# A change to a kernel

A Trainium2 kernel in raw Bass. Each change is traced through the code before it is run; then its result is given, and at the end why.

## The inputs

From the reference program:

~~~python
D_MODEL = 1024
BATCH = 1
SEQ = 128
DEPTH = 2
DEC_BATCH = 1
DEC_SEQ = 512
PAST_LEN = 128
GRID_W = 64
N_EVEN = (DEPTH + 1) // 2
N_ODD = DEPTH // 2
EPS = 1e-6
D_A = D_MODEL // 2
A_BLOCKS = 8
A_BS = D_A // A_BLOCKS
A_CONV = 4
A_C = 8.0
D_B = D_MODEL // 2
POOL_WINDOWS = (2, 4, 8, 16)
B_GROUPS = len(POOL_WINDOWS)
B_GS = D_B // B_GROUPS
D_C = D_MODEL // 2
C_CONV = 31
HEAD_DIM = 64
N_Q_HEADS = (D_MODEL // 2) // HEAD_DIM
N_KV_HEADS = 2
D_ATT = N_Q_HEADS * HEAD_DIM
D_KV = N_KV_HEADS * HEAD_DIM
Q_BLOCK = 128
ROPE_THETA = 10000.0
D_FF = 2816
N_EXPERTS = 8
TOP_K = 2
D_FF_E = 1408
D_IN_EVEN = 2 * D_A + D_B
D_IN_ODD = 2 * D_C + D_ATT + 2 * D_KV
kernel_name = 'hybrid_diffusion_prefix_trunk_step'
~~~

The reference program's inputs, by name, type and shape:

~~~text
x_prompt: float32 [1, 128, 1024]
x_sample: float32 [1, 512, 1024]
c: float32 [1, 1024]
state_rglru: float32 [1, 1, 2, 512]
cache_k: float32 [1, 1, 128, 2, 64]
cache_v: float32 [1, 1, 128, 2, 64]
c_ctx: float32 [1024]
w_mod: float32 [2, 1024, 6144]
b_mod: float32 [2, 6144]
norm1: float32 [2, 1024]
norm2: float32 [2, 1024]
ev_w_in: float32 [1, 1024, 1536]
a_conv_w: float32 [1, 4, 512]
a_conv_b: float32 [1, 512]
a_w_r: float32 [1, 2, 8, 64, 64]
a_b_r: float32 [1, 2, 512]
a_w_i: float32 [1, 2, 8, 64, 64]
a_b_i: float32 [1, 2, 512]
a_lam: float32 [1, 2, 512]
b_w_pool: float32 [1, 4, 128, 128]
b_scale: float32 [1, 512]
ev_w_out: float32 [1, 1024, 1024]
od_w_in: float32 [1, 1024, 1792]
c_conv_w: float32 [1, 31, 512]
c_conv_b: float32 [1, 512]
c_ln_g: float32 [1, 512]
c_ln_b: float32 [1, 512]
q_norm: float32 [1, 64]
k_norm: float32 [1, 64]
od_w_out: float32 [1, 1024, 1024]
ff_w1: float32 [1, 1024, 2816]
ff_w3: float32 [1, 1024, 2816]
ff_w2: float32 [1, 2816, 1024]
moe_w_router: float32 [1, 1024, 8]
moe_b_router: float32 [1, 8]
moe_w1: float32 [1, 8, 1024, 1408]
moe_w3: float32 [1, 8, 1024, 1408]
moe_w2: float32 [1, 8, 1408, 1024]
norm_f: float32 [1024]
~~~

## The kernel

This version passes the check below. Parts that the changes do not touch are left out, as marked.

~~~python
from contextlib import ExitStack
import numpy as np
import concourse.bass as bass
from concourse import mybir
F32 = mybir.dt.float32
F32R = mybir.dt.float32r
I32 = mybir.dt.int32
U32 = mybir.dt.uint32
ALU = mybir.AluOpType
ACT = mybir.ActivationFunctionType
AX_X = mybir.AxisListType.X
AX_XY = mybir.AxisListType.XY
P = 128
D = 1024
KT = D // P
TP, TS = 128, 512
T = TP + TS
TT = T // P
TH = T // 2
# ... lines 20 to 29 left out
NE = 8
# ... lines 31 to 40 left out
HW, H0 = T + 8, 8
EIN, EOUT, FF, OIN, OOUT, MOE = 0, 6, 10, 50, 57, 61
# ... lines 43 to 61 left out
def taken_before(r):
# ... lines 63 to 65 left out
    for n in range(MOE):
# ... lines 67 to 69 left out
WHOLE = (slice(0, D), slice(D, 2 * D))
# ... lines 71 to 82 left out
IDENT, BEFORE, SWAP = range(3)
def hybrid_trunk_step(nc, a):
    ctx = ExitStack()
    with ctx:
        def sem(name):
            return ctx.enter_context(nc.semaphore(name))
        here = [16512]
        def place(name, shape, dt=F32, at=None):
            size = 4
            for n in shape[1:]:
                size *= n
            off = here[0] if at is None else at
            if at is None:
                here[0] += (size + 31) // 32 * 32
            return nc.alloc_sbuf_tensor_at(name, shape, dt, offset=off)
        xT = place("xT", [P, KT, T])
        at_hh, at_hl = here[0], here[0] + 4 * KT * HW
        h_wide = place("h_wide", [P, 2, KT, HW], F32R)
        h_both = h_wide[:, :, :, H0:HW]
        hh, hl = h_wide[:, 0, :, H0:HW], h_wide[:, 1, :, H0:HW]
# ... lines 103 to 108 left out
        at_spare = here[0]
        wg = place("wg", [P, 16, P])
        acc_ff = place("acc_ff", [P, 2, 2, 256], at=at_spare)
        yf = place("yf", [P, NC, HW], at=at_hh)[:, :, H0:HW]
        ii = place("ii", [P, NC, HW], at=at_hl)[:, :, H0:HW]
        mats = place("mats", [P, 3, P])
        ones = place("ones", [P, P])
# ... lines 116 to 130 left out
        iota8 = place("iota8", [P, NE])
        brow = place("brow", [P, NE])
        tok_id = place("tok_id", [P, TT])
        slots = place("slots", [P, TT, 2], I32)
        ids = place("ids", [P, NE, TT], I32)
        ids_now = place("ids_now", [P, TT], I32)
        slot_w = place("slot_w", [P, NE, TT])
# ... lines 138 to 140 left out
        scratch = here[0]
        xrows = place("xrows", [P, TT, D], at=scratch)
        prow = place("prow", [P, 3, P], at=scratch + 4 * TT * D)
        off = scratch
# ... lines 145 to 160 left out
        top = off
        g_both = place("g_both", [P, 2, JT, T], F32R, at=scratch)
        g_hi, g_lo = g_both[:, 0], g_both[:, 1]
        top = max(top, scratch + 8 * JT * T)
        off = scratch
# ... lines 166 to 196 left out
        top = max(top, off)
        pt = [place("pt0", [P, 5, TS], at=at_hh), place("pt1", [P, 5, TS], at=at_hl)]
        ptp = sin_t.rearrange("p (a c) -> p a c", a=4)
        q_wide = place("q_wide", [P, 4, TS], F32R, at=at_spare)
        q_keep = place("q_keep", [P, TS], F32R, at=at_rows)
        at_qf = scratch + 4 * NC * (656 + 688)
        q_tall = place("q_tall", [P, NC, T], F32R, at=at_qf)
        k_high = [place(f"k_high{e}", [P, T], F32R, at=at_tmp + 4 * PADW * e) for e in range(2)]
        k_low = [place("k_low0", [P, T], F32R, at=at_tmp + 8 * PADW), place("k_low1", [P, T], F32R, at=at_qf + 4 * T * (NC + 1))]
# ... lines 206 to 215 stand in the diff
        ix8 = place("ix8", [P, TT, 8], U32)
        ixf = place("ixf", [P, TT, 2])
# ... lines 218 to 231 stand in the diff
        rows_y4 = place("rows_y4", [P, 4, 4, P], at=at_spare)
        rows_y2 = place("rows_y2", [P, 2, TT, P], at=at_spare)
        yb = tmp[:, 0:4:2, :]
        rows_c = place("rows_c", [P, TT, 2, D], at=scratch)
        norm_row = place("norm_row", [P, D], at=at_hh)
        gate_cols = place("gate_cols", [P, 2, KT, P], at=at_hl)
        z_ms, z_rs = rs[:, 0:TT], rs[:, 8:8 + TT]
        W13_END = 2 * (MOE + N_ITEM * (NE - 1) + N_UP)
        h_dram = nc.dram_tensor("h_rows", (T, D), F32).ap()
        y_dram = nc.dram_tensor("y_rows", (Y_TILES, P, D), F32).ap()
        assert top <= nc.sbuf_usable_end, (top, nc.sbuf_usable_end)
        ps = ctx.enter_context(nc.psum_tensor("ps", [P, 8, 512], F32))
# ... lines 244 to 285 left out
        chain = sem("chain")
# ... lines 287 to 321 left out
        kv_stored = sem("kv_stored")
# ... lines 323 to 350 left out
        r_members = sem("r_members")
        r_ranks = sem("r_ranks")
        r_d = sem("r_d")
        r_exp = sem("r_exp")
# ... lines 355 to 362 stand in the diff
        iota_in = sem("iota_in")
        zeros_set = sem("zeros_set")
        y_zero = sem("y_zero")
        ids_copied = sem("ids_copied")
# ... lines 367 to 384 left out
        ident = mats[:, IDENT, :]
        def sil(h, width=TH):
            return tmp[:, h, 0:width]
        def gf(h, width=TH):
# ... lines 389 to 458 left out
        def _(sp):
# ... lines 460 to 580 left out
            sp.dma_start(norm_row[:, :], a["norm_f"].rearrange("(o c) -> o c", o=1).to_broadcast([P, D])).then_inc(x_in, 16)
# ... lines 582 to 587 left out
        def _(act):
            act.dma_start(mats[:, :, :], a["const_mats"].rearrange("m p c -> p m c")).then_inc(mats_in, 16)
# ... lines 590 to 617 left out
            def split_hi(c, i=0, parts=WHOLE, fine=False, which=(0, 1)):
                n, slot = c + 4 * i, ring_of(c) % 4
                for h in which:
                    act.wait_ge(slot_in[slot][h], 16 * (landed(ring_of(c)) + i))
                    if c >= 2:
                        act.wait_ge(gemm_out, 2 * (n - 2) + (h + 1 if fine else 2))
                    act.activation(hi[c % 2][:, parts[h]], raw[slot][:, parts[h]], ACT.Copy).then_inc(hi_done, 1)
# ... lines 625 to 629 left out
            def mod_row(first, count=1):
                for q in range(first, first + count):
# ... lines 632 to 634 left out
                    act.activation(mrow[:, q % 2, :], ps[0:2, mod_bank(q), 0:256], ACT.Copy).then_inc(mod_rows, 1)
# ... lines 636 to 645 left out
            for g in range(1, 10, 2):
# ... lines 647 to 649 left out
                act.activation(xT[:, 4 * q:4 * q + 4, t * P:(t + 1) * P],
                               ps[:, X_BANKS[g % 3], :].rearrange("p (k c) -> p k c", k=4), ACT.Copy).then_inc(x_kept, 1)
# ... lines 652 to 663 left out
            def shift_hi(i, layer, which):
                act.wait_ge(mod_set, i + 1)
                act.activation(sh_h, mod[:, layer, 24 * which:24 * which + KT, :], ACT.Copy).then_inc(n_shift, 1)
# ... lines 667 to 679 left out
            act.activation(wr_hi[:, :, :], wr_raw[:, :, :], ACT.Copy).then_inc(wr_h, 1)
# ... lines 681 to 695 left out
            for c in range(6):
                split_hi(EIN + c + 2)
# ... lines 698 to 731 left out
            act.activation(sm[0:8, 0:16, :].rearrange("p a b -> p (a b)"), ps[0:8, 2, 0:P], ACT.Copy).then_inc(st_kept, 1)
            for c in range(NC):
                act.wait_ge(e_y, c + 1)
                act.activation(hh[:, c, :], tmp[:, 2 + c % 2, 0:T], ACT.Copy).then_inc(e_yhi, 1)
            for c in range(3):
                split_hi(EOUT + c + 2)
# ... lines 738 to 748 left out
            split_hi(FF + 1)
            root(1)
            def ff13_evac(n, j, f):
# ... lines 752 to 758 left out
                for h in range(2):
                    act.wait_ge(f_gate, at + h + 1)
                    act.activation(g_hi[:, j, h * TH:(h + 1) * TH], gf(h), ACT.Copy).then_inc(f_hi, 1)
# ... lines 762 to 766 left out
            for f in range(2):
                n0 = FF + N_ITEM * f
                for j in range(8):
                    ff13_evac(n0 + j, j, f)
                    split_hi(n0 + j + 2)
                for j in (8, 9):
                    ff13_evac(n0 + j, j, f)
                    split_hi(n0 + j + 2, 0, PART)
                split_hi(n0 + N_UP, 0, DOWN)
                ff13_evac(n0 + JT - 1, JT - 1, f)
                split_hi(n0 + N_UP + 1, 0, DOWN)
                for m in range(KT):
                    if f and m == KT - 1:
                        norm2_hi(m)
                    split_hi(n0 + N_UP + m + 2, 0, DOWN if m < KT - 2 else WHOLE)
# ... lines 782 to 791 left out
            for p in range(7):
                split_hi(OIN + p + 2)
# ... lines 794 to 802 left out
            act.activation(vt[:, 2:6, :], ps[:, 4, 0:512].rearrange("p (a b) -> p a b", a=4), ACT.Copy).then_inc(v_kept, 1)
            for j in range(NC):
                act.wait_ge(o_rope, j + 1)
                act.activation(q_wide[HEADS[1], j, :], qf[HEADS[1], j, TP:T], ACT.Copy).then_inc(q_hi, 1)
                if j:
                    act.wait_ge(q_set, j)
                act.activation(q_keep[HEADS[0], :], qf[HEADS[0], j, TP:T], ACT.Copy).then_inc(q_hi, 1)
                act.wait_ge(q_lo, 2 * j + 2)
                act.activation(q_tall[HEADS[0], j, TP:T], q_keep[HEADS[0], :], ACT.Copy).then_inc(q_set, 1)
            act.wait_ge(o_rope, 5)
            act.wait_ge(v_kept, 2)
            for e in range(2):
                for part in (e, 1 - e):
                    act.activation(k_high[e][HEADS[part], :], kk[HEADS[e], :], ACT.Copy).then_inc(q_hi, 1)
            def kept(s):
# ... lines 818 to 821 left out
                if t == 0:
                    act.activation(ptp[:, h % 2, :], ps[:, 4, 0:P], ACT.Copy).then_inc(a_kept, 1)
                else:
                    act.activation(pt[h % 2][:, :, (t - 1) * P:t * P], ps[:, 4:6, :].rearrange("p a b -> p (a b)")[:, 0:T].rearrange("p (k c) -> p k c", k=5),
                                   ACT.Copy).then_inc(a_kept, 1)
            def normed(s):
                width = P if s % TT == 0 else T
                act.wait_ge(a_sum, s + 1)
                act.activation(pp[:, s % 2, 0:width], pp[:, s % 2, 0:width], ACT.Copy, scale=am[:, 3, s % 2:s % 2 + 1]).then_inc(a_norm, 1)
            def head_hi(h):
                act.wait_ge(a_pv, h + 1)
                r = slice(HD * (h // 4), HD * (h // 4) + HD)
                act.activation(hh[r, 4 + h % 4, 0:TP], ps[r, 7, 0:TP], ACT.Copy)
                act.activation(hh[r, 4 + h % 4, TP:T], ps[r, 6, 0:TS], ACT.Copy).then_inc(a_ohi, 1)
# ... lines 836 to 865 left out
            for c in range(NC):
# ... lines 867 to 869 left out
                elif c == 0:
# ... lines 871 to 874 left out
                act.activation(hh[:, c, :], tmp[:, c % 2, 0:T], ACT.Copy).then_inc(l_hi, 1)
            for c in range(4):
                if c < 2:
                    split_hi(OOUT + c + 2)
            squares(3, lambda k: (evac, 2 * (OOUT + k // 2 + 1)))
            root(3)
            for k in range(KT):
                act.wait_ge(n_t, k + 1)
                for lo_t, hi_t, cond in SEGS:
                    last = act.activation(hf[:, k, lo_t:hi_t], tmp[:, 2 + k % 2, lo_t:hi_t], ACT.Identity, bias=mod[:, 1, 24 + k, cond:cond + 1])
# ... lines 885 to 892 stand in the diff
                act.wait_ge(ht_turned, g + 1)
                act.activation(hrows[:, g // 2, 512 * (g % 2):512 * (g % 2) + 512], ps[:, g % 4, :], ACT.Copy).then_inc(ht_kept, 1)
# ... lines 895 to 906 stand in the diff
            def w13(e, width, halves):
                n0, more, f = MOE + N_ITEM * e, (N_ITEM // 4) * e, 2 + e
                token, early = by_token(width, halves), wide(width, halves) and not by_token(width, halves)
                sil2, gf2 = tmp[:, 0:2, 0:width], tmp[:, 2:4, 0:width]
# ... lines 911 to 930 left out
                def kept_pair(p, h=0):
                    inc = 4 // halves
                    if token:
                        act.wait_ge(gemm_out, 2 * (n0 + (2 * p + 3 if p < JP - 1 else N_UP)))
                        act.activation(g_hi[:, 2 * p:2 * p + 2, 0:P], gated_t(p % 2), ACT.Copy).then_inc(f_hi, 4)
                        return
                    act.wait_ge(evac, 2 * (n0 + 2 * p) + inc * (h + 1))
                    act.activation(g_hi[:, 2 * p:2 * p + 2, h * TH:h * TH + width], gf2, ACT.Copy).then_inc(f_hi, inc)
                def kept_odd(h=0):
                    if token:
                        act.wait_ge(gemm_out, 2 * (n0 + N_UP + 1))
                        act.activation(g_hi[:, JT - 1, 0:P], ps[:, 5, 0:P], ACT.Copy).then_inc(f_hi, 2)
                        return
                    act.wait_ge(evac, 2 * (n0 + JT - 1) + 4 // halves * (h + 1))
                    act.activation(g_hi[:, JT - 1, h * TH:h * TH + width], gf(h, width), ACT.Copy).then_inc(f_hi, 2 // halves)
                def ahead(q, which=(0, 1)):
                    parts = WHOLE if q < JT - 1 else PART if q < N_UP else DOWN_PAIR[(q - N_UP) % 2]
                    split_hi(MOE + q, more, parts, halves == 1, which)
# ... lines 949 to 984 left out
            def gather(e):
                size, before = tables(e)
                def tile(g):
                    act.wait_ge(g_turned, before + g + 1)
                    act.activation(hh[:, :, g * P:(g + 1) * P].rearrange("p (a b) c -> p a b c", a=2),
                                   turned_in(g), ACT.Copy).then_inc(g_hi_kept, 1)
                tiles_of(act, size, tile)
            def w2(e, width, halves, last):
                n0, more = MOE + N_ITEM * e + N_UP, (N_ITEM // 4) * e
                token = by_token(width, halves)
                def kept(q):
# ... lines 996 to 999 left out
                    elif q:
                        act.wait_ge(y_turned, KT * e + 2 * q)
                    for h in range(halves):
                        act.wait_ge(gemm_out, 2 * (n0 + 2 * q + 1) + 2 // halves * (h + 1))
                        src = token_in(q % 2, 1) if token else down_in(q, h, halves)[:, :, 0:width]
                        act.activation(yb[:, :, h * TH:h * TH + width], src, ACT.Copy).then_inc(evac, 4 // halves)
                def ahead(r, which=(0, 1)):
                    if r < KT:
                        split_hi(MOE + N_UP + r, more, DOWN_PAIR[r % 2], halves == 1, which)
                    elif not last:
                        split_hi(MOE + N_UP + r, more, WHOLE, halves == 1, which)
# ... lines 1011 to 1040 left out
        def _(pe):
            def passes(out, w_hi, w_lo, v_hi, v_lo, first, last):
                pe.matmul(out, w_hi, v_hi, start=first, stop=False, skip_group_check=True)
                pe.matmul(out, w_hi, v_lo, start=False, stop=False, skip_group_check=True)
                return pe.matmul(out, w_lo, v_hi, start=False, stop=last, skip_group_check=True)
            def passes_wide(bank, width, w_hi, w_lo, both, first, last):
                pe.matmul(ps[:, bank, 0:2 * width].rearrange("p (a c) -> p a c", a=2), w_hi, both, start=first, stop=False, skip_group_check=True)
                return pe.matmul(ps[:, bank, 0:width], w_lo, both[:, 0], start=False, stop=last, skip_group_check=True)
# ... lines 1049 to 1058 left out
            def fold():
                q = waiting.pop()
                pe.wait_ge(mod_rows, among(q) + 1)
                for i in range(2):
                    at = 256 + 2 * (q % N_MOD * 2 + i)
                    last = pe.transpose(ps[:, mod_bank(q), at:at + 2], mrow[:, q % 2, i * P:(i + 1) * P], ident[0:2, 0:2])
                last.then_inc(mod_folded, 1)
            def mod_chunk(q):
                r = ring_of_mod(q)
                w = raw[r % 4][:, :].rearrange("p (k c) -> p k c", k=KT)
                for k in range(KT):
# ... lines 1070 to 1073 left out
                    last = pe.matmul(ps[0:2, mod_bank(q), 0:256], cs[:, k, :], w[:, k, :], start=k == 0, stop=k == KT - 1, skip_group_check=True)
# ... lines 1075 to 1083 left out
            def mod_sum(q, bank):
                pe.wait_ge(mod_acc, among(q) + 1)
                for i in range(2):
                    for c in range(2):
                        at = 336 + 4 * i + 2 * c
                        last = pe.matmul(ps[:, bank, at:at + 2], acc_of(q)[:, c, i * P:(i + 1) * P], ones[:, 0:2], start=True, stop=True, skip_group_check=True)
# ... lines 1090 to 1193 left out
            for u in (1, 0):
                if u == 0:
                    pe.wait_ge(st_last, 1)
                    pe.transpose(ps[0:8, 2, 0:P], sm[:, 8, :], ident).then_inc(st_turned, 1)
# ... lines 1198 to 1264 left out
            for i in range(5):
                pe.wait_ge(o_sq, i + 1)
                for h in range(2):
                    last = pe.matmul(ps[0:10, 4 + h, 0:TH], hsel[:, i, 0:10], tmp[:, i % 2, h * TH:(h + 1) * TH],
                                     start=i == 0, stop=i == 4, skip_group_check=True)
                last.then_inc(o_sum, 1)
            pe.wait_ge(o_var, 1)
            for t in range(4):
                last = pe.transpose(ps[:, 4, t * P:(t + 1) * P], vf[:, (t + 1) * P:(t + 2) * P], ident)
            last.then_inc(v_turned, 1)
            pe.transpose(ps[:, 5, 0:P], vf[:, 0:P], ident)
            pe.transpose(ps[:, 5, P:2 * P], krow[:, :], ident)
# ... lines 1277 to 1284 left out
            def swap(i):
# ... lines 1286 to 1288 left out
                pe.matmul(ps[:, 6, 0:TS], mats[:, SWAP, :], (qf[:, i, :] if i < 4 else kf[:, :])[:, TP:T],
# ... lines 1290 to 1295 left out
            pe.transpose(ps[:, 5, 2 * P:3 * P], kf[:, 0:P], ident).then_inc(v_turned, 1)
            def turn(s):
# ... lines 1298 to 1300 left out
                if s % TT == 0:
                    pe.transpose(ps[:, 4, 0:P], pp[:, s % 2, 0:P], ident).then_inc(a_t, 1)
                    return
                for k in range(5):
                    last = pe.transpose(ps[:, 4 + k // 4, (k % 4) * P:(k % 4 + 1) * P], pp[:, s % 2, k * P:(k + 1) * P], ident)
                last.then_inc(a_t, 1)
            def weigh(h, k):
# ... lines 1308 to 1314 left out
                last = pe.matmul(ps[r, 6, 0:TS], vt[:, 1 + k, r], pt[h % 2][:, k, :], start=k == 0, stop=k == 4, skip_group_check=True)
# ... lines 1316 to 1345 left out
            for c in range(NC):
                for lo_t, hi_t, cond in SEGS:
                    p0 = (0, GC_S - 15)[cond]
                    last = pe.matmul(ps[:, cond, 0:hi_t - lo_t], ones[:, :], vp[:, c, p0:p0 + hi_t - lo_t],
                                     start=c == 0, stop=c == NC - 1, skip_group_check=True)
            last.then_inc(l_mean, 1)
            for c in range(NC):
                pe.wait_ge(l_sq, c + 1)
                for lo_t, hi_t, cond in SEGS:
                    last = pe.matmul(ps[:, 2 + cond, 0:hi_t - lo_t], ones[:, :], tmp[:, c % 2, lo_t:hi_t],
                                     start=c == 0, stop=c == NC - 1, skip_group_check=True)
# ... lines 1357 to 1379 left out
            for t in range(TT):
                last = pe.transpose(ps[:, 4, NE * t:NE * (t + 1)], lgt[:, t * P:(t + 1) * P], ident[0:NE, 0:NE])
            last.then_inc(r_turned, 1)
            for g in range(2 * TT):
                if g >= 4:
                    pe.wait_ge(ht_kept, g - 3)
# ... lines 1386 to 1418 stand in the diff
            def turn_rows(g):
                for k in range(KT):
                    last = pe.transpose(ps[:, 2 + 4 * (g % 2) + k // 4, (k % 4) * P:(k % 4 + 1) * P],
                                        rows_g[:, g % 2, k * P:(k + 1) * P], ident)
# ... lines 1423 to 1442 left out
            def w13(e, width, halves, following):
                n0 = MOE + N_ITEM * e
                token = by_token(width, halves)
                def halves_of(u, k):
                    return [x[(MOE + u) % 2][:, :].rearrange("p (w k c) -> p w k c", w=2, k=k) for x in (hi, lo)]
# ... lines 1448 to 1481 left out
                def turn_gated(p, s):
                    pe.wait_ge(evac, 2 * (n0 + 2 * p) + 4)
                    for j in range(2):
                        last = pe.transpose(ps[:, 4 * s, (2 + j) * P:(3 + j) * P], tmp[:, 2 + j, 0:P], ident)
# ... lines 1486 to 1532 left out
            def w2(e, width, halves, following):
                n0 = MOE + N_ITEM * e + N_UP
                hidden = 2 * JT * (e + 3)
                token = by_token(width, halves)
                def pair(q, between=None):
                    for b in range(2):
# ... lines 1539 to 1542 left out
                        wh, wl = [x[(MOE + b) % 2][:, :].rearrange("p (i k c) -> p i k c", i=2, k=4) for x in (hi, lo)]
# ... lines 1544 to 1572 left out
                def turn_odd():
# ... lines 1574 to 1576 left out
                    return pe.transpose(ps[:, 5, 0:P], tmp[:, 2, 0:P], ident)
                def turn(m):
# ... lines 1579 to 1581 left out
                    for g, rows in gather_tiles(width, halves):
                        last = pe.transpose(ps[0:rows, y_bank(m % 2, g, halves), (g % 4) * P:(g % 4 + 1) * P],
                                            yb[:, m % 2, g * P:g * P + rows], ident)
# ... lines 1585 to 1602 left out
                elif halves == 1:
# ... lines 1604 to 1625 left out
            pe.wait_ge(r_ids, NE)
# ... lines 1627 to 1635 left out
            pe.wait_ge(evac, 2 * (MOE + N_ITEM * NE))
# ... lines 1637 to 1649 left out
        def _(dve):
            links = [0]
            def link(ins):
                links[0] += 1
                ins.then_inc(chain, 1)
                dve.wait_ge(chain, links[0])
            def split_lo(c, i=0, parts=WHOLE, which=(0, 1)):
                n = c + 4 * i
                for h in which:
                    dve.wait_ge(hi_done, 2 * n + h + 1)
                    dve.tensor_tensor(lo[c % 2][:, parts[h]], raw[ring_of(c) % 4][:, parts[h]], hi[c % 2][:, parts[h]].bitcast(F32),
                                      ALU.subtract).then_inc(lo_done, 1)
            dve.memset(prow[:, :, :], 0.0).then_inc(prow_zero, 1)
            dve.memset(ones[:, :], 1.0).then_inc(ones_set, 1)
# ... lines 1664 to 1941 left out
            for f in range(2):
                n0, s0 = FF + N_ITEM * f, (JT + KT) * f
                for j in range(10):
                    ff13_evac(n0 + j, j, f)
                    split_lo(n0 + j + 2, 0, WHOLE if j < 8 else PART)
                    if j == 9:
                        split_lo(n0 + N_UP, 0, DOWN)
                    accumulate(s0 + j)
                ff13_evac(n0 + JT - 1, JT - 1, f)
                split_lo(n0 + N_UP + 1, 0, DOWN)
# ... lines 1952 to 1954 left out
                for m in range(KT):
# ... lines 1956 to 1958 left out
                    split_lo(n0 + N_UP + m + 2, 0, DOWN if m < KT - 2 else WHOLE)
# ... lines 1960 to 1996 left out
            for p in range(7):
                raw_out(6 + p, OIN + p, ODD[p], z_odd)
                split_lo(OIN + p + 2)
# ... lines 2000 to 2053 left out
            for s in range(NH * TT + 8):
                if s < NH * TT:
# ... lines 2056 to 2059 left out
                    if s % TT == 0:
                        dve.tensor_reduce(low, ps[:, 2 * (s % 2), 0:P], AX_X, ALU.min).then_inc(a_max, 1)
# ... lines 2062 to 2099 left out
            for c in range(4):
                residual_pair(c % 2, OOUT + c, c, 1)
                if c < 2:
                    split_lo(OOUT + c + 2)
# ... lines 2104 to 2110 left out
                last.then_inc(n_t, 1)
            t_of(0)
            t_of(1)
            for k in range(KT):
                dve.wait_ge(n_hi, 3 * KT + k + 1)
# ... lines 2116 to 2127 stand in the diff
            for t in range(TT):
                last = dve.max_index(ix8[:, t, :], mx8[:, t, :], lg[:, t, :])
# ... lines 2130 to 2157 stand in the diff
            link(dve.tensor_tensor(cnt[:, 0, :], cnt[:, 1, :], cnt[:, 2, :], ALU.add))
            for i in range(2, len(SIZES) - 1):
                link(dve.tensor_tensor(cnt[:, 0, :], cnt[:, 0, :], cnt[:, 1 + i, :], ALU.add))
            link(dve.tensor_copy(size_of[:, :], cnt[0:1, 0, :]))
            own, one = len(SIZES) + 1, len(SIZES) + 2
            link(dve.tensor_scalar(cnt[:, own, :], cnt[:, 1, :], 0.0, float(TILES[0]), ALU.mult, ALU.add))
            for i in range(len(SIZES) - 1):
                link(dve.scalar_tensor_tensor(out=cnt[:, own, :], in0=cnt[:, 1 + i, :], scalar=float(TILES[i + 1] - TILES[i]), in1=cnt[:, own, :],
                                              op0=ALU.mult, op1=ALU.add))
            link(dve.memset(cnt[:, one, :], 1.0))
            link(dve.tensor_tensor_scan(cnt[:, 0, :], cnt[:, one, :], cnt[:, own, :], 0.0, ALU.mult, ALU.add))
            link(dve.tensor_copy(tiles_after[:, :], cnt[0:1, 0, :]))
# ... lines 2170 to 2204 stand in the diff
            def w13(e, width, halves):
                n0, more, f = MOE + N_ITEM * e, (N_ITEM // 4) * e, 2 + e
                token, summed = by_token(width, halves), wide(width, halves) and not by_token(width, halves)
                sil2, gf2 = tmp[:, 0:2, 0:width], tmp[:, 2:4, 0:width]
                def sum_pair(p):
# ... lines 2210 to 2214 left out
                    dve.tensor_reduce(sil2, b.rearrange("p j (a c) -> p j c a", a=2), AX_X, ALU.add).then_inc(f_silu, 2)
                def gate_pair(p, h=0):
# ... lines 2217 to 2222 left out
                    if summed:
                        b = pair_in(p, 0, 1, halves)[:, :, 0:2 * width]
                        dve.tensor_reduce(gf2, b.rearrange("p j (a c) -> p j c a", a=2), AX_X, ALU.add).then_inc(evac, 2)
# ... lines 2226 to 2238 left out
                def sum_odd():
# ... lines 2240 to 2242 left out
                    dve.tensor_reduce(sil(0, width), b.rearrange("p (a c) -> p c a", a=2), AX_X, ALU.add).then_inc(f_silu, 1)
                def gate_odd(h=0):
# ... lines 2245 to 2248 left out
                    if summed:
                        b = odd_in_bank(0, 1)[:, 0:2 * width]
                        dve.tensor_reduce(gf(0, width), b.rearrange("p (a c) -> p c a", a=2), AX_X, ALU.add).then_inc(evac, 2)
# ... lines 2252 to 2263 left out
                def ahead(q, which=(0, 1)):
                    parts = WHOLE if q < JT - 1 else PART if q < N_UP else DOWN_PAIR[(q - N_UP) % 2]
                    split_lo(MOE + q, more, parts, which)
# ... lines 2267 to 2311 left out
            def w2(e, width, halves, last):
                n0, more = MOE + N_ITEM * e + N_UP, (N_ITEM // 4) * e
                token = by_token(width, halves)
                def rows_of(m):
# ... lines 2316 to 2322 left out
                    elif m >= 2:
# ... lines 2324 to 2327 left out
                    for g, rows in gather_tiles(width, halves):
                        src = yb[:, u, 0:P] if token else ps[0:rows, y_bank(u, g, halves), (g % 4) * P:(g % 4 + 1) * P]
                        ins = dve.tensor_scalar(mine[0:rows, g, :], src,
                                                slot_w[0:rows, bass.ds(e, 1), g:g + 1].rearrange("p a b -> p (a b)"), None, ALU.mult)
                    ins.then_inc(y_rows, 1)
                def add(q):
                    if wide(width, halves) and not token:
                        dve.wait_ge(gemm_out, 2 * (n0 + 2 * q + 2))
                        b = down_in(q, 0, halves)[:, :, 0:2 * width]
                        dve.tensor_reduce(yb[:, :, 0:width], b.rearrange("p i (a c) -> p i c a", a=2), AX_X, ALU.add).then_inc(evac, 4)
                def ahead(r, which=(0, 1)):
                    if r < KT:
                        split_lo(MOE + N_UP + r, more, DOWN_PAIR[r % 2], which)
                    elif not last:
                        split_lo(MOE + N_UP + r, more, WHOLE, which)
# ... lines 2343 to 2372 left out
            for c in range(2):
                for k in range(KT):
                    last = dve.tensor_scalar(gate_cols[:, c, k, :], ones[:, :], gate_of(1, 1, k, c), None, ALU.mult)
# ... lines 2376 to 2396 left out
        def _(pool):
            pool.dma_start(edge[:, :, :], a["const_edge"].rearrange("(o g) c -> o g c", o=1).to_broadcast([P, NC, 16])).then_inc(small_in, 16)
            pool.dma_start(iota8[:, :], a["const_iota"].to_broadcast([P, NE])).then_inc(small_in, 16)
            pool.dma_start(tok_id[:, :], a["const_tok"]).then_inc(small_in, 16)
            pool.dma_start(brow[:, :], a["moe_b_router"].to_broadcast([P, NE])).then_inc(small_in, 16)
# ... lines 2402 to 2422 left out
            with pool.Fori(0, Y_TILES) as i:
                wait_apart(pool, evac, 2 * (FF + i))
                pool.dma_start(y_dram[bass.ds(i, 1)].rearrange("o p (a c) -> p (o a) c", c=P),
                               zeros[:, :].rearrange("p (o c) -> p o c", o=1).to_broadcast([P, D // P, P])).then_inc(y_zero, 16)
# ... lines 2427 to 2431 left out
            for j in range(C_CONV):
# ... lines 2433 to 2435 left out
                else:
                    pool.tensor_scalar(tmp[:, 3, 0:conv_w], gp[:, c, j:j + conv_w], w, None, ALU.mult).then_inc(pchain, 1)
                    pool.wait_ge(pchain, 2 * j)
                    ins = pool.tensor_tensor(vp[:, c, 0:conv_w], vp[:, c, 0:conv_w], tmp[:, 3, 0:conv_w], ALU.add)
                    ins.then_inc(c_pool if j == C_CONV - 1 else pchain, 1)
                    if j < C_CONV - 1:
# ... lines 2442 to 2448 stand in the diff
            def tables(e):
                return (pool.value_load(size_of[0:1, bass.ds(e, 1)], min_val=0, max_val=len(SIZES) - 1),
                        pool.value_load(tiles_before[0:1, bass.ds(e, 1)], min_val=0, max_val=Y_TILES - TT))
            def gather_any(e):
                size, before = tables(e)
                if not isinstance(e, int):
                    wait_apart(pool, g_turned, before)
                pool.tensor_copy(ids_now[:, :], ids[:, bass.ds(e, 1), :].rearrange("p a g -> p (a g)")).then_inc(ids_copied, 1)
# ... lines 2457 to 2486 left out
            pool.wait_ge(r_ids, 1)
# ... lines 2488 to 2492 left out
            pool.wait_ge(r_ids, NE)
# ... lines 2494 to 2505 left out
def shape_constants():
    f = np.float32
    mats = np.zeros((3, P, P), f)
    mats[0] = np.eye(P)
    mats[1] = np.triu(np.ones((P, P)), 1)
# ... lines 2511 to 2514 left out
    mats[2] = swap
    edge = np.ones((4, 16), f)
# ... lines 2517 to 2532 left out
    return {"const_mats": mats, "const_edge": edge,
            "const_cos": np.cos(table).astype(f), "const_sin": np.sin(table).astype(f), "const_hsel": hsel,
            "const_hspread": hspread, "const_iota": np.arange(8, dtype=f)[None],
            "const_tok": (np.arange(P)[:, None] + P * np.arange(5)[None]).astype(f), "const_iota_t": np.arange(640, dtype=f)[None]}
# ... lines 2537 to 2559 left out
~~~

## The check

Each version is built for the chip and then run in the instruction-level simulator with its race detector on. The run must end, and the outputs must be finite and agree with the reference within bounds. A version can fail by a data race, a semaphore race, a deadlock, NaN or inf, wrong values, a read of memory that it has not written, or a refusal by the build. The simulator fills memory that was never written with NaN and refuses most reads of bytes that still belong to an earlier tile.

## Change 1, to the kernel above

~~~diff
--- before.py
+++ after.py
@@ -206,10 +206,14 @@
         HEADS = [slice(0, HD), slice(HD, P)]
         hf = place("hf", [P, KT, T], at=scratch)
         hrows = place("hrows", [P, TT, D], at=scratch + 4 * KT * T)
-        iota_t = place("iota_t", [P, T], at=scratch + 8 * KT * T)
-        hot = [place("hot0", [P, TT, T], F32R, at=scratch + 8 * KT * T + 4 * T),
-               place("hot1", [P, TT, T], F32R, at=scratch)]
-        top = max(top, scratch + 8 * KT * T + 4 * T + 4 * TT * T)
+        iota_p = place("iota_p", [P, P], at=scratch + 8 * KT * T)
+        info = place("info", [P, TT, NE, TT, 4], F32R, at=scratch + 8 * KT * T + 4 * P)
+        at_hot = scratch + 8 * KT * T + 4 * P + 16 * TT * NE * TT
+        hot_a = place("hot_a", [P, 4, TT, P], F32R, at=at_hot)
+        hot_b = place("hot_b", [P, 3, TT, P], F32R, at=at_spare)
+        hot_c = place("hot_c", [P, 1, TT, P], F32R, at=at_hh + 8 * KT * HW - 4 * TT * P)
+        hot = [hot_a[:, e] for e in range(4)] + [hot_b[:, e] for e in range(3)] + [hot_c[:, 0]]
+        top = max(top, at_hot + 16 * TT * P)
         scratch_end, here[0] = here[0], at_tmp
         lg = place("lg", [P, TT, NE])
         mx8 = place("mx8", [P, TT, 8])
@@ -218,14 +222,16 @@
         gw = place("gw", [P, TT, 2])
         comb = place("comb", [P, TT, NE])
         members = place("members", [P, 2, TT, NE])
-        both = place("both", [P, TT, NE])
+        both = place("both", [P, TT + 1, NE])
+        passed = place("passed", [P, TT, NE])
+        block_of = place("block_of", [P, TT, NE])
         rank = place("rank", [P, TT, NE])
         slotf = place("slotf", [P, TT, 2])
         tok_w = place("tok_w", [P, TT, NE, 4], F32R)
         base8 = place("base8", [P, NE])
         cnt = place("cnt", [P, 3 + len(SIZES), NE])
         lgt = place("lgt", [NE, T])
-        info_t = place("info_t", [4, T])
+        own_block = place("own_block", [P, NE * TT, TT])
         assert here[0] <= at_tmp + 16 * PADW
         here[0] = scratch_end
         rows_g = place("rows_g", [P, 2, D], at=at_spare)
@@ -355,8 +361,6 @@
         r_tables = sem("r_tables")
         r_hot = sem("r_hot")
         r_info = sem("r_info")
-        r_info_kept = sem("r_info_kept")
-        r_info_turned = sem("r_info_turned")
         r_ids = sem("r_ids")
         ht_turned = sem("ht_turned")
         ht_kept = sem("ht_kept")
@@ -885,8 +889,6 @@
                 last.then_inc(n_aff, 1)
                 act.wait_ge(n_aff, k + 1)
                 act.activation(hh[:, k, :], hf[:, k, :], ACT.Copy).then_inc(n_hi, 1)
-            for c in range(2):
-                split_hi(MOE + c)
             act.wait_ge(r_mm, 1)
             act.activation(lgt[:, :].rearrange("p (h t) -> p h t", h=2), ps[0:NE, 4:6, 0:TH], ACT.Copy).then_inc(r_mm_kept, 1)
             for g in range(2 * TT):
@@ -895,12 +897,8 @@
                 if g == 3:
                     act.wait_ge(r_d, 1)
                     act.activation(gw[:, :, 1], gw[:, :, 1], ACT.Exp).then_inc(r_exp, 1)
-            for e in range(NE):
-                act.wait_ge(r_info, e + 1)
-                if e:
-                    act.wait_ge(r_info_turned, e)
-                act.activation(info_t[:, :].rearrange("p (h t) -> p h t", h=2), ps[0:4, 4 + 2 * (e % 2):6 + 2 * (e % 2), 0:TH],
-                               ACT.Copy).then_inc(r_info_kept, 1)
+            for c in range(2):
+                split_hi(MOE + c)
             def tables(e):
                 return (act.value_load(size_of[0:1, bass.ds(e, 1)], min_val=0, max_val=len(SIZES) - 1),
                         act.value_load(tiles_before[0:1, bass.ds(e, 1)], min_val=0, max_val=NE * TT))
@@ -1386,33 +1384,18 @@
                 for k in range(4):
                     last = pe.transpose(ps[:, g % 4, k * P:(k + 1) * P], hf[:, 4 * (g % 2) + k, (g // 2) * P:(g // 2 + 1) * P], ident)
                 last.then_inc(ht_turned, 1)
-                if g == 9:
+                if g == 3:
                     pe.wait_ge(r_members, 1)
-                    for t in range(TT + 1):
-                        out = ps[:, 5, NE * t:NE * (t + 1)]
-                        for b in range(min(t, TT)):
-                            last = pe.matmul(out, ones[:, :], both[:, b, :], start=b == 0, stop=t == TT and b == TT - 1, skip_group_check=True)
-                        if t < TT:
-                            last = pe.matmul(out, mats[:, BEFORE, :], both[:, t, :], start=t == 0, stop=True, skip_group_check=True)
-                    last.then_inc(r_ranks, 1)
-            pe.wait_ge(ht_kept, 2 * TT)
-            for e in range(NE + 1):
-                if e < NE:
-                    pe.wait_ge(r_hot, e + 1)
-                    if e >= 2:
-                        pe.wait_ge(r_info_kept, e - 1)
-                    for h in range(2):
-                        for t in range(TT):
-                            last = pe.matmul(ps[0:4, 4 + 2 * (e % 2) + h, 0:TH], tok_w[:, t, e, :], hot[e % 2][:, t, h * TH:(h + 1) * TH],
-                                             start=t == 0, stop=t == TT - 1)
-                    last.then_inc(r_info, 1)
-                if e:
-                    pe.wait_ge(r_info_kept, e)
-                    if e >= 3:
-                        pe.wait_ge(r_ids, e - 2)
-                    for g in range(TT):
-                        last = pe.transpose(ps[:, 2 + (e - 1) % 2, 4 * g:4 * g + 4], info_t[:, g * P:(g + 1) * P], ident[0:4, 0:4])
-                    last.then_inc(r_info_turned, 1)
+                    pe.matmul(ps[:, 5, 0:NE * (TT + 1)], mats[:, BEFORE, :], both[:, :, :].rearrange("p t e -> p (t e)"),
+                              start=True, stop=False, skip_group_check=True)
+                    pe.matmul(ps[:, 5, NE:NE * (TT + 1)], ones[:, :], passed[:, :, :].rearrange("p t e -> p (t e)"),
+                              start=False, stop=True, skip_group_check=True).then_inc(r_ranks, 1)
+            for e in range(NE):
+                pe.wait_ge(r_hot, e + 1)
+                for t in range(TT):
+                    last = pe.matmul(ps[:, 6 + e % 2, 4 * TT * e:4 * TT * (e + 1)], hot[e][:, t, :],
+                                     info[:, t, e, :, :].rearrange("p b c -> p (b c)"), start=t == 0, stop=t == TT - 1, skip_group_check=True)
+                last.then_inc(r_info, 1)
             def tables(e):
                 return (pe.value_load(size_of[0:1, bass.ds(e, 1)], min_val=0, max_val=len(SIZES) - 1),
                         pe.value_load(tiles_before[0:1, bass.ds(e, 1)], min_val=0, max_val=NE * TT))
@@ -2116,12 +2099,16 @@
                 dve.tensor_tensor(hl[:, k, :], hf[:, k, :], hh[:, k, :].bitcast(F32), ALU.subtract).then_inc(n_lo, 1)
                 if k + 2 < KT:
                     t_of(k + 2)
-            for c in range(2):
-                split_lo(MOE + c)
+            def over(ap, width):
+                return ap.to_broadcast([P, TT, width])
+            def each_tile(ap):
+                return over(ap.rearrange("p (o e) -> p o e", o=1), NE)
+            for t in range(TT):
+                for c in (0, 3):
+                    dve.tensor_scalar(tok_w[:, t, :, c], iota8[:, :], 0.0, tok_id[:, t:t + 1], ALU.mult, ALU.add)
+            dve.memset(both[:, TT, :], 0.0)
             dve.wait_ge(r_turned, 1)
-            for t in range(TT):
-                last = dve.tensor_tensor(lg[:, t, :], ps[:, 4, NE * t:NE * (t + 1)], brow[:, :], ALU.add)
-            link(last)
+            link(dve.tensor_tensor(lg[:, :, :], ps[:, 4, 0:NE * TT].rearrange("p (t e) -> p t e", t=TT), each_tile(brow[:, :]), ALU.add))
             for t in range(TT):
                 last = dve.max(mx8[:, t, :], lg[:, t, :])
             link(last)
@@ -2130,28 +2117,53 @@
             link(last)
             dve.tensor_tensor(gw[:, :, 1], mx8[:, :, 1], mx8[:, :, 0], ALU.subtract).then_inc(r_d, 1)
             link(dve.tensor_copy(ixf[:, :, :], ix8[:, :, 0:2]))
-            for t in range(TT):
-                for k in range(2):
-                    last = dve.tensor_scalar(members[:, k, t, :], iota8[:, :], ixf[:, t, k:k + 1], None, ALU.is_equal)
+            for k in range(2):
+                last = dve.tensor_tensor(members[:, k, :, :], each_tile(iota8[:, :]), over(ixf[:, :, k:k + 1], NE), ALU.is_equal)
             link(last)
-            dve.tensor_tensor(both[:, :, :], members[:, 0, :, :], members[:, 1, :, :], ALU.add).then_inc(r_members, 1)
+            link(dve.tensor_tensor(both[:, 0:TT, :], members[:, 0, :, :], members[:, 1, :, :], ALU.add))
+            last = dve.tensor_copy(passed[:, 0, :], both[:, 0, :])
+            for t in range(1, TT):
+                link(last)
+                last = dve.tensor_tensor(passed[:, t, :], passed[:, t - 1, :], both[:, t, :], ALU.add)
+            last.then_inc(r_members, 1)
             dve.wait_ge(r_exp, 1)
             link(dve.tensor_scalar(gw[:, :, 0], gw[:, :, 1], 1.0, None, ALU.add))
             link(dve.reciprocal(gw[:, :, 0], gw[:, :, 0]))
             link(dve.tensor_tensor(gw[:, :, 1], gw[:, :, 1], gw[:, :, 0], ALU.mult))
-            for t in range(TT):
-                link(dve.tensor_scalar(comb[:, t, :], members[:, 1, t, :], gw[:, t, 1:2], None, ALU.mult))
-                last = dve.scalar_tensor_tensor(out=comb[:, t, :], in0=members[:, 0, t, :], scalar=gw[:, t, 0:1], in1=comb[:, t, :],
-                                                op0=ALU.mult, op1=ALU.add)
+            for k in range(2):
+                last = dve.tensor_tensor(members[:, k, :, :], members[:, k, :, :], over(gw[:, :, k:k + 1], NE), ALU.mult)
             link(last)
+            link(dve.tensor_tensor(comb[:, :, :], members[:, 0, :, :], members[:, 1, :, :], ALU.add))
             link(dve.tensor_copy(tok_w[:, :, :, 1], comb[:, :, :]))
             dve.tensor_tensor(tok_w[:, :, :, 2], comb[:, :, :], tok_w[:, :, :, 1].bitcast(F32), ALU.subtract)
-            for t in range(TT):
-                for c in (0, 3):
-                    last = dve.tensor_scalar(tok_w[:, t, :, c], iota8[:, :], 0.0, tok_id[:, t:t + 1], ALU.mult, ALU.add)
+            for k in range(2):
+                last = dve.tensor_tensor(members[:, k, :, :], each_tile(iota8[:, :]), over(ixf[:, :, k:k + 1], NE), ALU.is_equal)
             link(last)
             dve.wait_ge(r_ranks, 1)
+            link(dve.tensor_copy(rank[:, :, :], ps[:, 5, 0:NE * TT].rearrange("p (t e) -> p t e", t=TT)))
             link(dve.tensor_copy(cnt[:, 0, :], ps[:, 5, NE * TT:NE * (TT + 1)]))
+            slot_of = comb
+            link(dve.scalar_tensor_tensor(out=slot_of[:, :, :], in0=rank[:, :, :], scalar=1.0, in1=both[:, 0:TT, :], op0=ALU.add, op1=ALU.mult))
+            link(dve.tensor_scalar(slot_of[:, :, :], slot_of[:, :, :], -1.0, None, ALU.add))
+            link(dve.tensor_scalar(block_of[:, :, :], slot_of[:, :, :], float(P), None, ALU.is_ge))
+            for b in range(2, TT):
+                link(dve.scalar_tensor_tensor(out=block_of[:, :, :], in0=slot_of[:, :, :], scalar=float(P * b), in1=block_of[:, :, :],
+                                              op0=ALU.is_ge, op1=ALU.add))
+            link(dve.scalar_tensor_tensor(out=slot_of[:, :, :], in0=block_of[:, :, :], scalar=-float(P), in1=slot_of[:, :, :],
+                                          op0=ALU.mult, op1=ALU.add))
+            for b in range(TT):
+                last = dve.tensor_scalar(own_block[:, :, b], block_of[:, :, :].rearrange("p t e -> p (t e)"), float(b), None, ALU.is_equal)
+            link(last)
+            for c in range(4):
+                last = dve.tensor_tensor(info[:, :, :, :, c].rearrange("p t e b -> p (t e) b"), own_block[:, :, :],
+                                         tok_w[:, :, :, c:c + 1].bitcast(F32).rearrange("p t e c -> p (t e) c").to_broadcast([P, NE * TT, TT]), ALU.mult)
+            link(last)
+            dve.wait_ge(iota_in, 16)
+            dve.wait_ge(ht_turned, 2 * TT)
+            for e in range(NE):
+                for t in range(TT):
+                    last = dve.tensor_scalar(hot[e][:, t, :], iota_p[:, :], slot_of[:, t, e:e + 1], None, ALU.is_equal)
+                last.then_inc(r_hot, 1)
             for i, (width, halves) in enumerate(SIZES[:-1]):
                 last = dve.tensor_scalar(cnt[:, 1 + i, :], cnt[:, 0, :], float(width), None, ALU.is_gt)
             link(last)
@@ -2170,35 +2182,19 @@
             link(dve.tensor_tensor(cnt[:, 0, :], cnt[:, 0, :], cnt[:, own, :], ALU.subtract))
             dve.tensor_scalar(base8[:, :], cnt[:, 0, :], float(P), None, ALU.mult)
             dve.tensor_copy(tiles_before[:, :], cnt[0:1, 0, :]).then_inc(r_tables, 1)
-            link(dve.tensor_copy(rank[:, :, :], ps[:, 5, 0:NE * TT].rearrange("p (t e) -> p t e", t=TT)))
-            for t in range(TT):
-                last = dve.tensor_tensor(lg[:, t, :], rank[:, t, :], base8[:, :], ALU.add)
-            link(last)
+            for p in range(2):
+                dve.wait_ge(r_info, NE - 1 + p)
+                v = ps[:, 6 + p, 0:4 * TT * NE].rearrange("p (e g c) -> p e g c", e=NE, c=4)[:, p:NE:2]
+                dve.tensor_copy(ids[:, p:NE:2, :], v[:, :, :, 0])
+                link(dve.tensor_copy(slot_w[:, p:NE:2, :], v[:, :, :, 1]))
+                dve.tensor_tensor(slot_w[:, p:NE:2, :], slot_w[:, p:NE:2, :], v[:, :, :, 2], ALU.add).then_inc(r_ids, NE // 2)
+            for c in range(2):
+                split_lo(MOE + c)
+            link(dve.tensor_tensor(lg[:, :, :], rank[:, :, :], each_tile(base8[:, :]), ALU.add))
             for k in range(2):
-                link(dve.tensor_tensor(comb[:, :, :], lg[:, :, :], members[:, k, :, :], ALU.mult))
-                link(dve.tensor_reduce(slotf[:, :, k], comb[:, :, :], AX_X, ALU.add))
+                link(dve.tensor_tensor(mx8[:, :, :], lg[:, :, :], members[:, k, :, :], ALU.mult))
+                link(dve.tensor_reduce(slotf[:, :, k], mx8[:, :, :], AX_X, ALU.add))
             link(dve.tensor_copy(slots[:, :, :], slotf[:, :, :]))
-            link(dve.scalar_tensor_tensor(out=rank[:, :, :], in0=rank[:, :, :], scalar=1.0, in1=both[:, :, :], op0=ALU.add, op1=ALU.mult))
-            link(dve.tensor_scalar(rank[:, :, :], rank[:, :, :], -1.0, None, ALU.add))
-            def info(e):
-                dve.wait_ge(r_info_turned, e + 1)
-                v = ps[:, 2 + e % 2, 0:4 * TT].rearrange("p (g c) -> p g c", c=4)
-                dve.tensor_copy(ids[:, e, :], v[:, :, 0])
-                link(dve.tensor_copy(slot_w[:, e, :], v[:, :, 1]))
-                dve.tensor_tensor(slot_w[:, e, :], slot_w[:, e, :], v[:, :, 2], ALU.add).then_inc(r_ids, 1)
-            dve.wait_ge(iota_in, 16)
-            for e in range(NE):
-                if e == 1:
-                    dve.wait_ge(ht_turned, 2 * TT)
-                elif e >= 2:
-                    dve.wait_ge(r_info, e - 1)
-                for t in range(TT):
-                    last = dve.tensor_scalar(hot[e % 2][:, t, :], iota_t[:, :], rank[:, t, e:e + 1], None, ALU.is_equal)
-                last.then_inc(r_hot, 1)
-                if e >= 2:
-                    info(e - 2)
-            for e in range(NE - 2, NE):
-                info(e)
             def tables(e):
                 return (dve.value_load(size_of[0:1, bass.ds(e, 1)], min_val=0, max_val=len(SIZES) - 1),
                         dve.value_load(tiles_before[0:1, bass.ds(e, 1)], min_val=0, max_val=NE * TT))
@@ -2442,7 +2438,7 @@
                         pool.wait_ge(pchain, 2 * j + 1)
             pool.wait_ge(kv_stored, 32)
             pool.wait_ge(evac, 2 * MOE)
-            pool.dma_start(iota_t[:, :], a["const_iota_t"].to_broadcast([P, T])).then_inc(iota_in, 16)
+            pool.dma_start(iota_p[:, :], a["const_iota_t"][:, 0:P].to_broadcast([P, P])).then_inc(iota_in, 16)
             for t in range(TT):
                 pool.wait_ge(ht_kept, 2 * (t + 1))
                 pool.dma_start(h_dram[t * P:(t + 1) * P, :], hrows[:, t, :]).then_inc(out_rows[t] if t < 4 else h_stored, 16)
~~~

### Trace

1. Hunks in order.
 - SBUF: `iota_p`, `info`, `hot_a`, `hot_b`, `hot_c` replace `iota_t`, `hot0` and `hot1`.
 - Small tiles at `at_tmp`: `both` grows to 6 rows; `passed`, `block_of` and `own_block` are added; `info_t` goes.
 - Semaphores `r_info_kept` and `r_info_turned` go.
 - ACT: `split_hi(MOE + c)` moves behind the `ht` loop; the `info_t` copies go.
 - PE: ranks become two matmuls in bank 5 at `g == 3`; info becomes 8 groups in banks 6 and 7; the waits on `ht_kept`, `r_info_kept` and `r_ids` inside that block go.
 - DVE: broadcast operands, block arithmetic, `info` and `hot` earlier; `ids` in two halves; `split_lo` and `slots` later.
 - Pool: the iota DMA shrinks to 128 columns.

2. Space. With KT=8, T=640, TT=5, `info` starts at scratch+41472 and takes 16·5·8·5 = 3200 bytes. `hot_a` is 44672..54912, matching `16 * TT * P` = 10240. The old end was 56320, so it shrinks. `hot_b` is 3·5·128·4 = 7680 bytes, inside the 8192 of `wg`. `hot_c` is the last 2560 bytes of `h_wide`, which is exactly `hl[:, 7, :]`.

3. Is `hl[:, 7]` still needed when `hot_c` is written? The router matmuls read it before `r_mm`; DVE has waited `r_turned`, incremented by PE after the lines that follow `r_mm_kept`. The next writer of `hl` is the gather split, which follows the PE turns, and PE runs those after the info matmul for e=7. Ordered both ways.

4. `hot_b` shares bytes with `rows_g`. Pool gathers after `pool.wait_ge(r_ids, 1)`. The first increment to `r_ids` follows `dve.wait_ge(r_info, 7)`, so experts 0..6, including 4, 5, 6 in `hot_b`, have been consumed. Expert 7 lives in `hot_c`. The placement fits the early release.

5. Ranks. One matmul writes columns 0:48 of bank 5 with `start=True`: BEFORE times `both`, the sixth block being the zeros of `dve.memset(both[:, TT, :], 0.0)`. The second adds `ones` times `passed` into columns 8:48. Block 0 gets only its own prefix; block 3 adds the members of tiles 0..2; block 5 gets the total, which `cnt` reads at 40:48. The second has no `start`, and the first set the bits, so it accumulates as the Trainium skill's PSUM page states. Bank 5 was last read by ACT into `lgt`; the turning of `lgt` precedes this on PE.

6. Deadlock at `g == 3`? PE raises `ht_turned` to 4, then waits `r_members`. DVE reaches that after `r_turned`, with no wait on ACT between. ACT at g=3 waits `r_d`, which DVE gives before `r_members`. DVE's `r_exp` wait follows both. PE at g=4 needs `ht_kept` 1. No cycle.

7. Info arithmetic. A nonmember gets (rank+1)·0−1 = −1: block 0, and no iota entry equals −1. A member at slot 300 gets block 2 and in-block slot 44; `own_block` keeps only b=2. The output at partition 44, columns 20e+8..20e+11, receives its token and weights, which is `ids[44, e, 2]`. The two views merge legally: `info` strides 160 and 20 over e=8, `tok_w` strides 32 and 4.

8. Banks 6 and 7. Even experts use columns 20e of bank 6, odd ones bank 7. Each group's `start` clears bits of its bank only, and groups are serial, so earlier sums keep their data. For p=0 DVE waits `r_info` 7 while PE may write e=7 in bank 7; for p=1 it waits 8. No shared bank is open.

9. Does PE turn rows into bank 7 while p=1 is read? `turn_rows` uses banks 2,3 or 6,7. `pe.wait_ge(r_ids, NE)` stands before the expert work, and 4+4 reaches 8 only on the p=1 add. For banks 2 and 3, the removed `ht_kept` wait is replaced by a chain: gathered rows come from `h_dram`, whose stores wait on `ht_kept`. The gather's own wait on those stores lies in left-out lines.

10. `tok_w` is now written before `r_turned`. It lies about 1.8 KiB into `tmp` row 0, whose squares PE summed before the norm's root; ACT's remaining readers use rows 2 and 3. The load wait for `iota8` and `tok_id` cannot have stood in the replaced lines, since the old code used both there with none; it is earlier, and still precedes.

11. `slots` is now written after `r_ids`. Do readers lose cover? Their line is left out, but `rows_c` gathers rows at the end, after DVE work later in order than `slots`. Could expert 0's silu overwrite `lg` and `mx8` in `tmp` row 0 first? The GEMM needs the gathered `hl`, which DVE makes after `slots`. Ordered.

12. Moved splits. ACT's `split_hi` follows `g` loops that need only `r_d`; DVE's `split_lo` waits on it after `r_ids`, and PE's router path needs neither. Counts in `hi_done` and `lo_done` keep their order.

13. DVE data dependencies. `comb` is reused as `slot_of` after its readers, with links between. `members` is rebuilt as 0/1 and linked before `slots` uses it. `passed` is linked row by row. Step-0 broadcasts are input reads only.

14. `info` writes scratch+41472..44672 before `dve.wait_ge(iota_in, 16)`. Pool's iota DMA stands behind `kv_stored`, so the old `hot0` writes inherited that order, while `info` does not. Whether a stored K or V row occupies these bytes rests on left-out placement lines; no printed line shows an overlap. This stays an open possibility.

15. No printed line yields a certain fault. The riskiest new access is the gather into `rows_g` over `hot_b`, closed by `dve.wait_ge(r_info, NE - 1 + p)` ahead of the first `r_ids` increment. The residual risk is step 14, a race. The forecast is a pass.

Verdict before the run: it passes the check (chance of passing: 69 in 100).

### Result

The version failed with a data race.

~~~text
RaceCondition: Single-core race (core 0)
WRITE(info_127) without proper synchronization with prior op READ(vt_108) that updates kv_stored to 32, but this WRITE only waited on kv_stored >= 0. The prior op is SDMA packets on HWDGE queue of Activation (qActDynamicHW) engines 0,1,2,3,4,5,6,7,8,9,10,11,12,13,14,15 (#28 on engine 0).
Prior Instruction I-2181 : ACT DMACopy out=[dt.float32@out_new_v_dram_set:[[128, 128], [1, 128]]] in=[dt.float32@vt_108_set:[[768, 128], [1, 128]]] queue=qActDynamicHW mode=Copy oob_is_err=True cce_op=AluOpType.bypass single_packet=False ant_dge_precooked=True  update:S[kv_stored]+=16
Current Instruction I-25026 : DVE TensorTensor wait:S[chain]>=226 out=[dt.float32r@info_127_set:[[800, 128], [4, 200]]] in=[dt.float32@own_block_147_set:[[200, 128], [1, 200]], dt.float32@tok_w_143_set:[[160, 128], [4, 40], [0, 5]]] op=AluOpType.mult 
~~~

## Trying a fix

Step 14 found this fault. The DVE write to `info_127` overlaps the ACT-queue DMA read of `vt_108`, which updates `kv_stored` to 32. The write has inherited only `kv_stored >= 0`, because `dve.wait_ge(iota_in, 16)` comes after it. That wait has to precede all four `info` writes.

~~~diff
--- before.py
+++ after.py
@@ -2155,9 +2155,9 @@
                 last = dve.tensor_scalar(own_block[:, :, b], block_of[:, :, :].rearrange("p t e -> p (t e)"), float(b), None, ALU.is_equal)
             link(last)
+            dve.wait_ge(iota_in, 16)
             for c in range(4):
                 last = dve.tensor_tensor(info[:, :, :, :, c].rearrange("p t e b -> p (t e) b"), own_block[:, :, :],
                                          tok_w[:, :, :, c:c + 1].bitcast(F32).rearrange("p t e c -> p (t e) c").to_broadcast([P, NE * TT, TT]), ALU.mult)
             link(last)
-            dve.wait_ge(iota_in, 16)
             dve.wait_ge(ht_turned, 2 * TT)
             for e in range(NE):
~~~

Pool waits for `kv_stored` 32 and `evac` `2 * MOE` before it issues the iota DMA, so `iota_in` 16 carries both orders to every `info` write, and the later `hot` writes keep them. Pool's DMA needs no router result, so the moved wait closes no cycle. No count and no address changes. The remaining risk is another overlap that this race hid, in `hot_b`, `hot_c` or the small tiles, whose earlier users are partly left out. Chance of passing: 80 in 100.

The patched version passed the check.

The pass confirms that the early `info` writes were the fault and that the moved wait closes it; the patched version was not run on a chip. This is a cure: it adds no wait, moves one, and keeps the whole change. It gives up the freedom of the `info` products to run before the iota DMA lands. "That wait has to precede" is too strong: `dve.wait_ge(kv_stored, 32)` there would order the pair too.

## Why change 1 failed

The deciding rule comes from the Trainium skill's DMA page: only the full count of a DMA's completion semaphore shows that it has finished. Before the change these bytes were `iota_t`, filled by Pool behind `pool.wait_ge(kv_stored, 32)`, and `hot0`, written by DVE behind `iota_in`. A chip has the same missing order and could store overwritten V values; the version was not run on one, so how likely that is was not shown.

The trace in hindsight. Step 14 found the place and the lost wait, then left it undecided: "no printed line shows an overlap. This stays an open possibility." Step 15 then named the gather as the riskiest new access, kept this race only as a residual risk and forecast a pass.

The printed lines said more. `pool.wait_ge(kv_stored, 32)` stands just ahead of the `iota_t` DMA, and the whole range from scratch+41472 to scratch+44672 had been `iota_t` and `hot0`, both written only after that wait. The new `info` was the one write there that lost it, while `hot_a`, next to it, kept it. Together these made the race the likelier reading, although the position of `vt` itself is not printed.

Step 12 says the `g` loops "need only `r_d`"; ACT also waits `act.wait_ge(ht_turned, g + 1)`, which changes nothing here. The byte sums of step 2, the bank columns of steps 7 and 8 and the counts of step 4 hold on recount. The patched version showed no second fault.

To carry over. When a change gives scratch bytes to a new tile, list the waits that stood before every earlier writer of those bytes, including a wait inherited through another engine's DMA. Then check that each earlier access of those bytes that such a wait guarded is still ordered before every write of the new tile that overlaps it, by that wait or by another.
